# A change to a kernel

A Trainium2 kernel in Tile. Each change is traced through the code before it is run; then its result is given, and at the end why.

## The inputs

From the reference program:

~~~python
D_MODEL = 1024
BATCH = 1
SEQ = 256
DEPTH = 2
N_MIXERS = 4
EPS = 1e-6
Q_BLOCK = 128
CHUNK = 128
MLA_HEADS = 8
MLA_NOPE = 128
MLA_ROPE = 64
MLA_V = 128
MLA_Q_LORA = 384
MLA_KV_LORA = 256
ROPE_THETA = 10000.0
DIFF_HEADS = 8
DIFF_HD = D_MODEL // (2 * DIFF_HEADS)
MLSTM_HEADS = 8
MLSTM_QK = D_MODEL // 2 // MLSTM_HEADS
MLSTM_V = D_MODEL // MLSTM_HEADS
RET_HEADS = D_MODEL // 256
RET_QK = 256
RET_V = 2 * D_MODEL // RET_HEADS
FFN_HIDDEN = 2816
CONV_W = 3
DEPTH_2 = 1
HEAD_DIM = 64
MOBA_HEADS = 8
MOBA_BLOCK = 256
MOBA_TOPK = 3
DSA_HEADS = 8
DSA_MAX_TOPK = 256
IDX_HEADS = 8
IDX_DIM = 64
N_GROUPS = 4
EXPERTS_PER_GROUP = 8
N_EXPERTS = N_GROUPS * EXPERTS_PER_GROUP
EXPERT_TOPK = 2
EXPERT_FF = 512
DISPATCH_BLOCK = 256
Q_CHUNK = 128
RMS_EPS = 1e-6
NEG = -1e30
MOBA_WIDTH = MOBA_HEADS * HEAD_DIM
DSA_WIDTH = DSA_HEADS * HEAD_DIM
IDX_SCALE = (IDX_HEADS * IDX_DIM) ** -0.5
IN_COLS = sum(IN_SIZES)
SPLIT_POINTS = tuple(int(v) for v in np.cumsum(IN_SIZES)[:-1])
def setup_inputs(seed=0):
    out = dict(first_inputs(seed))
    for name, value in second_inputs(seed + 1).items():
        if name != "x":
            out[name + "_2"] = value
    return out
def setup_inputs(seed=0):
    import zlib
    import numpy as np
    out = dict(_drawn_inputs(seed))
    spreads = {}
    factors = {'ffn_conv_b': 3.262,
     'diff_subln_g': 3.859,
     'g_mix_2': 4.96,
     'g_ffn_2': 4.033,
     'b_group_2': 8.0,
     'b_expert_2': 8.0,
     'g_final_2': 2.836}
    for name, (base, spread) in spreads.items():
        noise = np.random.default_rng([zlib.crc32(name.encode()), seed]).standard_normal(out[name].shape)
        drawn = base * np.exp(spread * noise) if base else spread * noise
        out[name] = __import__('jax').numpy.asarray(drawn.astype(out[name].dtype))
    for name, factor in factors.items():
        out[name] = (out[name] * factor).astype(out[name].dtype)
    return out
~~~

## The kernel

This version passes the check below. Parts that the changes do not touch are left out, as marked.

~~~python
import itertools
import math
from contextlib import ExitStack, contextmanager
import numpy as np
import concourse.bass as bass
import concourse.tile as tile
from concourse import mybir
from concourse._compat import with_exitstack
FT = mybir.dt.float32
FR = mybir.dt.float32r
BF = mybir.dt.bfloat16
I32 = mybir.dt.int32
# ... lines 13 to 19 left out
T = 256
# ... lines 21 to 47 left out
class Net:
# ... lines 49 to 55 left out
        self.wp = pool("wp")
# ... lines 57 to 65 left out
    def ps(self, shape=(512,)):
        return self.t(self.pp, (512,), FT, "ps", 8)
    def acc(self):
        return [self.ps() for _ in range(2)]
    def small(self, n, tag=None, dt=FT, bufs=None):
# ... lines 71 to 73 left out
    def wload(self, src, shape):
# ... lines 75 to 77 left out
        t = self.t(self.wp, (n,), FT, "w", self.NW)
# ... lines 79 to 85 left out
    def pair(self, n, pool=None, tag="w", bufs=None):
        return [self.t(pool or self.sw, (n,), FR, tag + z, bufs or self.NS) for z in "hl"]
    def wsplit(self, raw, n, *where, eng=None, later=False):
        hi, lo = self.pair(n, *where)
# ... lines 90 to 96 left out
        self.nc.scalar.activation(v(hi), raw, AF.Copy)
        low = lambda: (eng or self.nc.vector).tensor_sub(v(lo), raw, v(hi).bitcast(FT))
        if later:
            return (hi, lo), low
        low()
        return hi, lo
    def mm3(self, out, a, b, start, stop):
        mm = self.nc.tensor.matmul
        mm(out, a[0], b[0], start=start, stop=False)
        mm(out, a[0], b[1], start=False, stop=False)
        mm(out, a[1], b[0], start=False, stop=stop)
    def bcast(self, pool, src, n=D, tag="gb"):
        t = self.t(pool, (n,), FT, tag, 1)
# ... lines 110 to 160 left out
    def settled(self):
        with ExitStack() as s:
            for x in self.after:
                s.enter_context(self.tc.issue_after(x))
            yield
    def evac(self, ps, hi, lo):
        a = self.nc.scalar.activation(hi, ps, AF.Copy)
        d = self.nc.vector.tensor_sub(lo, ps, hi.bitcast(FT))
        return a.ins, d.ins
    def transposed(self, y, n, hi, lo, b):
        for k0 in range(0, n, 4):
# ... lines 172 to 177 left out
            x = self.evac(pv, sl(hi), sl(lo))
# ... lines 179 to 181 left out
    def gain(self, src, eng=None):
        self.gp = self.t(self.dp, (D,), FT, "gain", 1)
# ... lines 184 to 186 left out
    def gained(self, b, eng):
        w = [self.t(self.np, (512,), FT, f"nu{n}", 2) for n in range(2)]
        for n in range(2):
            if eng[n]:
                sl = slice(n * 512, (n + 1) * 512)
# ... lines 192 to 195 left out
    def diag(self, r):
        dg = self.t(self.np, (128,), FT, "dg", 2)
# ... lines 198 to 204 left out
    def spun(self, w, r):
        self.nc.vector.tensor_scalar(w[0], w[0], r, None, op0=OP.mult)
        self.nc.scalar.activation(w[1], w[1], AF.Copy, scale=r)
# ... lines 208 to 211 left out
    def hi(self, q, xT, b, i):
        return self.nc.scalar.activation(xT[0][:, 4 * i:4 * i + 4, b * 128:(b + 1) * 128], q[i], AF.Copy)
    def lo(self, q, xT, b, i):
        sl = lambda x: x[:, 4 * i:4 * i + 4, b * 128:(b + 1) * 128]
        return self.nc.vector.tensor_sub(sl(xT[1]), q[i], sl(xT[0]).bitcast(FT))
    def both(self, q, xT, b):
        for i in range(2):
            a, d = self.hi(q, xT, b, i), self.lo(q, xT, b, i)
        self.after = [x.ins for x in (self.pool_ins, a, d)]
    def first(self, gnext):
        nc = self.nc
        xT = self.xt()
        with self.phase("np") as self.np, self.ordered():
# ... lines 225 to 227 left out
            for b in range(2):
                for i, p in enumerate(self.halves(self.h[:, b])):
                    self.square(p, s[b], i)
                self.rstd_begin(s[b])
                dg.append(self.diag(self.rstd_end(s[b])))
                w.append(self.gained(b, ((nc.gpsimd, nc.gpsimd), (nc.vector, nc.vector))[b]))
# ... lines 234 to 238 left out
    def finish(self, accs, g, gnext, work, steady=True):
        nc, v, h = self.nc, self.nc.vector, self.h
        sl = [slice(0, 512), slice(512, 1024)]
# ... lines 242 to 247 left out
        with self.ordered():
            sa, sh, u = [[self.small(8) for _ in range(2)] for _ in range(2)] + [[[None, None], [None, None]]]
            def mul(b, n):
                u[b][n] = self.t(self.np, (512,), FT, f"nu{n}", 2)
# ... lines 252 to 277 left out
            for i in range(2):
                self.hi(q0, xT, 0, i)
# ... lines 280 to 283 left out
            for i in range(2):
                self.lo(q0, xT, 0, i)
# ... lines 286 to 293 left out
            for i in range(2):
                a = self.hi(q1, xT, 1, i)
                early(xT, 1, i, 0)
                d = self.lo(q1, xT, 1, i)
                early(xT, 1, i, 1)
            self.after = [x.ins for x in (self.pool_ins, a, d)]
# ... lines 300 to 309 left out
    def out_mm(self, ks, bs=(0, 1), ns=(0, 1)):
# ... lines 311 to 314 left out
        for b in bs:
            for n in ns:
                for k in ks:
                    a = [x[:, k, b * 128:(b + 1) * 128] for x in aT]
                    self.mm3(accs[b][n], a, [x[:, n * 512:(n + 1) * 512] for x in pieces[k]], k == 0, k == 7)
# ... lines 320 to 342 left out
    def setup(self):
        nc = self.nc
        self.tiles, self.head, self.begun = [], None, None
        self.eps = self.small(1, "eps", bufs=1)
        nc.gpsimd.memset(self.eps, EPS)
        keep = lambda shape, tag, dt=FT: self.t(self.cp, shape, dt, tag, 1)
# ... lines 349 to 351 left out
        self.h = self.t(self.hp, (2, D), FT, "h", 1)
# ... lines 353 to 355 left out
        c = self.t(self.cp, (C_PM,), FT, "consts", 1)
        nc.sync.dma_start(c, self.ins["consts"][:, :C_PM])
        nc.sync.dma_start(self.h[:, 1], xv[:, 1])
        self.dense = self.t(self.dp, (C_N - C_COS,), FT, "dense", 1)
# ... lines 360 to 365 left out
    def pipe(n, *stages, drain=()):
        state = {}
        for t in range(n + len(stages) - 1):
            if 0 <= t - n < len(drain):
                drain[t - n]()
            for lag, stage in enumerate(stages):
                if 0 <= t - lag < n:
                    state[t - lag] = stage(t - lag, state.get(t - lag))
    def late_consts(self):
        raw = self.t(self.lp, (2, 128), FT, "raw", 1)
        for t, at, n in ((raw.rearrange("p a b -> p (a b)"), C_TRI, 256), (self.dense, C_COS, C_N - C_COS)):
            self.nc.sync.dma_start(t, self.ins["consts"][:, at:at + n])
        self.nc.gpsimd.tensor_copy(self.ranks, raw)
    def A(self, shape, tag, dt=FT, bufs=1):
        return self.t(self.ap, shape, dt, tag, bufs)
    def zeroed(self, tag):
        z = self.A((T,), "rw", bufs=2)
        out = [self.pair(T, self.ap, f"{tag}{j}", 1) for j in range(2)]
        self.nc.gpsimd.memset(z, 0.0)
        for j in range(2):
            r = slice(64 * (1 - j), 64 * (1 - j) + 64)
# ... lines 387 to 389 left out
    def rope_split(self, ps, out):
        v = self.nc.vector
        u = self.A((T,), "ru")
        def put(w):
            v.tensor_add(u, u, w)
            for j, (hi, lo) in enumerate(out):
                r = slice(64 * j, 64 * j + 64) if len(out) > 1 else slice(0, 128)
                self.nc.scalar.activation(hi[r], u[r], AF.Copy)
                v.tensor_sub(lo[r], u[r], hi[r].bitcast(FT))
        return self.rope_from(ps, u, True, put)
    def rope_from(self, ps, out, later=False, put=None):
        nc = self.nc
        u = out
        w = self.A((T,), "rw", bufs=2)
        nc.scalar.activation(u, ps, AF.Copy)
        for q in range(4):
            a, b = 32 * q, 32 * (q ^ 1)
            nc.scalar.activation(w[a:a + 32], ps[b:b + 32], AF.Copy)
        nc.gpsimd.tensor_mul(u, u, self.cos)
        nc.gpsimd.tensor_mul(w, w, self.sin)
        if put:
            return lambda: put(w)
# ... lines 412 to 414 left out
    def mla_begin(self):
        nc = self.nc
        w = lambda n: self.ins[n][0]
        t = [self.t(self.wp, (4096,), FT, "w", self.NW) for _ in range(2)]
# ... lines 419 to 427 left out
    def mla_split(self, j, *where):
        out = []
        for i, n in ((0, 768), (1, 640)):
            raw = self.lat_w[i][:, j * n:(j + 1) * n]
            hi, lo = where[i] if len(where) > i else self.pair(n)
            self.nc.scalar.activation(hi, raw, AF.Copy)
            self.nc.vector.tensor_sub(lo, raw, hi.bitcast(FT))
            out.append((hi, lo))
        self.lat[j] = out
    def mla(self, xT):
        nc, ins, A = self.nc, self.ins, self.A
        w = lambda n: ins[n][0]
        tu, tq = self.mla_w
        gq, gk = self.gl
        for g in self.gl:
            nc.gpsimd.tensor_scalar(g, g, -0.5, None, op0=OP.mult)
        with self.phase("mla") as self.ap:
            cq = [A((3, T), f"cq{i}", FR) for i in range(2)]
            ck = [A((2, T), f"ck{i}", FR) for i in range(2)]
            kr = self.zeroed("kr")
            accs = [self.acc() for _ in range(2)]
            def latent(b, ks, parts=(0, 1)):
                for k in ks:
                    a = [x[:, k, b * 128:(b + 1) * 128] for x in xT]
                    for i in parts:
                        n = (384, 320)[i]
                        self.mm3(accs[b][i][:, :n], a, [x[:, k % 2 * n:(k % 2 + 1) * n] for x in self.lat[k // 2][i]], k == 0, k == 7)
            for j in range(2):
                if j:
                    self.mla_split(j)
                for b in range(2):
                    latent(b, (2 * j, 2 * j + 1))
            big = [A((2048,), t, FR).rearrange("p (z n) -> p z n", z=2) for t in ("kn", "v")]
            part = lambda x, n: [x[:, z, :n] for z in range(2)]
            self.mla_split(2, part(A((2048,), "vl", FR).rearrange("p (z n) -> p z n", z=2), 768))
            self.mla_split(3, part(big[0], 768), part(big[1], 640))
            kvp = {}
            def kv_split(q, k):
                kvp[q, k], low = self.wsplit(tu[:, k * 2048 + q * 1024:k * 2048 + (q + 1) * 1024], 1024, later=True)
                return low
            kv_split(0, 0)()
            kv_low = kv_split(0, 1)
            pkr = self.ps()
            ys = A((2048,), "knl").rearrange("p (b n) -> p b n", b=2)
            yr = [A((T,), "qrh", bufs=2) for _ in range(2)]
            yq = [A((2 * T,), "P", bufs=2) for _ in range(2)]
            class Norm:
                def __init__(n, i):
                    n.i, n.w, n.g = i, (384, 256)[i], (gq, gk)[i]
                    n.y = [ys[:, b, :n.w] if i else yq[b][:, :n.w] for b in range(2)]
                    n.p = [accs[b][i][:, :n.w] for b in range(2)]
                    n.s = self.small(2)
                def square(n, b):
                    nc.scalar.activation(n.y[b], n.p[b], AF.Square, accum_out=n.s[:, b:b + 1], scale=math.sqrt(384 / n.w))
                def root(n):
                    v = nc.vector
                    x, r, n.y1, t = [self.small(2) for _ in range(4)]
                    nc.scalar.activation(r, n.s, AF.Sqrt, scale=1.0 / 384.0, bias=self.eps)
                    v.tensor_scalar(x, n.s, 1.0 / 384.0, EPS, op0=OP.mult, op1=OP.add)
                    v.reciprocal(n.y1, r)
                    v.tensor_mul(t, n.y1, n.y1)
                    v.tensor_mul(t, t, x)
                    v.scalar_tensor_tensor(n.y1, t, -3.0, n.y1, op0=OP.add, op1=OP.mult)
                    for b in range(2):
                        v.scalar_tensor_tensor(n.y[b], n.p[b], n.y1[:, b:b + 1], n.g, op0=OP.mult, op1=OP.mult)
            def rope_rows(b):
                z = yr[b].rearrange("p (w z c d) -> p w z c d", w=2, z=2, c=2)
                src = accs[b][1][:, 256:320].rearrange("p (c d) -> p c d", c=2)
                for j in range(2):
                    nc.scalar.activation(z[:, 0, j], src, AF.Copy)
                    for c in range(2):
                        nc.scalar.activation(z[:, 1, j, c], src[:, 1 - c], AF.Copy)
            def turned_kv(b):
                r = self.transposed(ys[:, b, :256], 2, ck[0], ck[1], b)
                for w in range(2):
                    nc.tensor.transpose(pkr[:, w * T + b * 128:w * T + (b + 1) * 128], yr[b][:, w * 128:(w + 1) * 128], self.ident)
                return r
            def turned_q(b):
                return self.transposed(yq[b], 3, cq[0], cq[1], b)
            def value(q, b):
                p = self.ps()
                for k in range(2):
                    wv = [x.rearrange("p (h c) -> p h c", h=4)[:, :, 128:] for x in kvp[q, k]]
                    self.mm3(p.rearrange("p (h c) -> p h c", h=4), [x[:, k, b * 128:(b + 1) * 128] for x in ck], wv, k == 0, k == 1)
                return p
            def key(q, hh):
                p = self.ps()
                for k in range(2):
                    self.mm3(p[:, :T], [x[:, hh * 256:hh * 256 + 128] for x in kvp[q, k]], [x[:, k, :] for x in ck], k == 0, k == 1)
                self.evac(p[:, :T], *[x[:, 4 * q + hh] for x in kn])
            def value_out(q, b):
                self.evac(value(q, b), *[x[:, b, q * 512:(q + 1) * 512] for x in v])
            for b in range(2):
                latent(b, range(4, 8), (1,))
            def rope_keys():
                v = nc.vector
                u, w = A((T,), "ru"), A((T,), "rw", bufs=2)
# ... lines 525 to 539 stand in the diff
                nkv.square(1)
                nkv.root()
                kv_low()
                for b in range(2):
                    rope_rows(b)
                latent(0, range(4, 8), (0,))
# ... lines 546 to 552 stand in the diff
                first, lows = zip(*rope_weights(0, 0, True))
                kn = [x.rearrange("p (h t) -> p h t", h=8) for x in self.split_tiles(2048, "kn")]
                v = [x.rearrange("p (b d) -> p b d", b=2) for x in self.split_tiles(2048, "v")]
                value_out(0, 0)
                for hh in range(3):
                    key(0, hh)
                turned_q(0)
# ... lines 560 to 591 stand in the diff
                sc = self.ps().rearrange("p (b k) -> p b k", b=2)
                for b in range(2):
                    bs = slice(b * 128, (b + 1) * 128)
                    self.mm3(sc[:, b], [x[:, bs] for x in qn], [x[:, hd] for x in kn], True, False)
                    self.mm3(sc[:, b], [x[:, bs] for x in qr], kr[hd % 2], False, True)
                mx = self.small(2)
                nc.vector.reduce_max(mx, sc, axis=AX.X)
                nc.vector.tensor_scalar(mx, mx, -scale, None, op0=OP.mult)
                pb = A((2, T), "P", bufs=2)
                sm = self.small(2)
                for b in range(2):
                    nc.scalar.activation(pb[:, b], sc[:, b], AF.Exp, scale=scale, bias=mx[:, b:b + 1], accum_out=sm[:, b:b + 1])
                rc = self.small(2)
                self.positive = sm[:, 0:1]
                nc.vector.reciprocal(rc, sm)
                for b in range(2):
                    nc.vector.tensor_scalar(pb[:, b], pb[:, b], rc[:, b:b + 1], None, op0=OP.mult)
                if hd == 0:
                    value_out(1, 0)
                    for hh in range(4):
                        key(1, hh)
                    value_out(1, 1)
                return [pb[:, b] for b in range(2)]
            def values(hd, pT):
                po = self.ps()[:, :T]
                for kb in range(2):
                    self.mm3(po, [x[:, kb, hd * 128:(hd + 1) * 128] for x in v], [x[:, kb] for x in pT], kb == 0, kb == 1)
                self.evac(po, oT[0][:, hd], oT[1][:, hd])
            step = lambda k: lambda: self.out_step(k)
            self.out_begin(oT, w("mla_w_o"))
            self.pipe(8, project, scores, lambda hd, pb: self.att_T(pb, True), values, drain=(step(0), step(1), step(2)))
        return self.proj_out(self.to_ffn(ins["norm_g"][0, 1], ins["norm_g"][1, 0]))
    def split_tiles(self, n, tag, bufs=1):
        return [self.A((n,), tag + x, FR, bufs) for x in ("", "l")]
    def att_T(self, pr, split=False):
        pt = self.ps().rearrange("p (k q) -> p k q", k=2)
        for b in range(2):
            for kb in range(2):
                self.nc.tensor.transpose(pt[:, kb, b * 128:(b + 1) * 128], pr[b][:, kb * 128:(kb + 1) * 128], self.ident)
        if split:
            pT = self.pair(2 * T, self.ap, "PT", 2)
            self.evac(pt.rearrange("p k q -> p (k q)"), *pT)
            return [x.rearrange("p (k q) -> p k q", k=2) for x in pT]
        pT = self.A((2, T), "PT", bufs=2)
        self.nc.scalar.activation(pT, pt, AF.Copy)
        return pT
    def bproj(self, out, w, xT, sl=slice(0, T), ks=range(8)):
        for k in ks:
            self.mm3(out[:, sl], [x[:, k * 128:(k + 1) * 128] for x in w], [x[:, k, sl] for x in xT], k == 0, k == 7)
    def aproj_part(self, p, pc, xT, b, ks):
        for k in ks:
            a = [x[:, k, b * 128:(b + 1) * 128] for x in xT]
            self.mm3(p[b], a, [x[:, (k % 2) * 512:(k % 2 + 1) * 512] for x in pc[k // 2]], k == 0, k == 7)
    def aproj_head(self, t, n=3):
        with self.settled():
            pc = [self.wsplit(t[0][:, j * 1024:(j + 1) * 1024], 1024) for j in range(n)]
        def early(xT, b, i, lo):
            self.begun = self.begun or (self.acc(), pc)
            for k in range(4 * i, min(4 * i + 4, 2 * n)):
                for j in range(2 - lo):
                    w = pc[k // 2][j][:, (k % 2) * 512:(k % 2 + 1) * 512]
                    self.nc.tensor.matmul(self.begun[0][b], xT[lo][:, k, b * 128:(b + 1) * 128], w, start=k + j + lo == 0, stop=False)
        return [t], early
    def aproj(self, tw, xT, out):
        split = lambda j: self.wsplit(tw[:, j * 1024:(j + 1) * 1024], 1024)
        if self.begun:
            p, pc = self.begun
            self.begun = None
        else:
            p, pc = self.acc(), []
        for j in range(len(pc), 4):
            with self.settled():
                pc.append(split(j))
            for b in range(2):
                self.aproj_part(p, pc, xT, b, (2 * j, 2 * j + 1))
        for b in range(2):
            self.nc.vector.tensor_copy(out(b), p[b])
    def chunk(self, tw, n, c):
        return self.wsplit(tw[:, :8 * n].rearrange("p (k n) -> p k n", k=8)[:, :, c * 128:(c + 1) * 128], 1024)
    def diff_head(self):
# ... lines 672 to 678 left out
        nc, ins, A = self.nc, self.ins, self.A
# ... lines 680 to 685 left out
    def diff_heads(self, xT, wq, scale, lag):
        nc, ins, A = self.nc, self.ins, self.A
        with self.phase("diff") as self.ap:
# ... lines 689 to 703 left out
            oT, cur = [], {}
            def project(hd, _):
                q, hh = hd // 4, hd % 4
                if hh == 0:
                    cur["k"] = self.wload(wq[:, :, 1024 + q * 512:1024 + (q + 1) * 512], (8, 512))[0]
                    cur["q"] = self.wload(wq[:, :, q * 512:(q + 1) * 512], (8, 512))[0]
                p = self.ps()[:, :T]
                self.bproj(p, self.chunk(cur["k"], 512, hh), xT)
                kp = A((T,), "kp", bufs=KB)
                nc.scalar.activation(kp, p, AF.Copy)
                p = self.ps()[:, :T]
                self.bproj(p, self.chunk(cur["q"], 512, hh), xT)
                qq = A((T,), "dq", bufs=KB)
                nc.scalar.activation(qq, p, AF.Copy)
                bias = A((2, T), "bias", bufs=2)
                with self.settled():
                    nc.gpsimd.tensor_scalar(bias, self.const(C_DIST, 512).rearrange("p (b k) -> p b k", b=2), -(2.0 ** -(hd + 1)) / scale, None, op0=OP.mult)
                return qq, kp, bias
            def weigh(hd, st):
# ... lines 723 to 725 left out
                for b in range(2):
                    for j in range(2):
                        r = slice(64 * j, 64 * j + 64)
                        nc.tensor.matmul(sc2[j][:, b], qq[r, b * 128:(b + 1) * 128], kp[r], start=True, stop=True)
                for b in range(2):
# ... lines 731 to 738 left out
                    pa.append((s, sm, rc))
# ... lines 740 to 748 left out
            group = {hd: (g, n) for g, n in ((0, 3), (3, 3), (6, 2)) for hd in range(g, g + n)}
            def values(hd, pT):
                g, n = group[hd]
                if hd == g:
                    cur[g] = A((2, n, 128), f"o{n}"), self.small(8)
                o, s8 = cur[g]
                po = self.ps()[:, :T].rearrange("p (b d) -> p b d", b=2)
                for b in range(2):
                    for kb in range(2):
                        nc.tensor.matmul(po[:, b], pT[:, kb, b * 128:(b + 1) * 128], v[:, kb, hd * 128:(hd + 1) * 128], start=kb == 0, stop=kb == 1)
                nc.scalar.activation(o[:, :, hd - g], po, AF.Copy)
                for b in range(2):
                    j = self.t(self.dp, (512,), BF, "junk", 1)
                    i = b * n + hd - g
                    nc.scalar.activation(j[:, :128], o[:, b, hd - g], AF.Square, accum_out=s8[:, i:i + 1])
            def normed(g):
                o, s8 = cur[g]
# ... lines 766 to 769 left out
            def put(p, at):
                hi, lo = [at(x) for x in oT]
                a = nc.scalar.activation(hi, p, AF.Copy, scale=sg)
                d = nc.vector.scalar_tensor_tensor(lo, p, sg, hi.bitcast(FT), op0=OP.mult, op1=OP.subtract)
                return a.ins, d.ins
            def turn(g):
                if g == 0:
                    oT[:] = self.xt()
                o, n = cur[g][0], group[g][1]
                for b in range(2):
# ... lines 780 to 782 left out
                    self.after = put(p[:, :n * 128].rearrange("p (h t) -> p h t", h=n), lambda x: x[:, g:g + n, b * 128:(b + 1) * 128])
# ... lines 784 to 823 left out
    def group_scores(self, q, k):
        mm = self.nc.tensor.matmul
        scs = [self.ps() for _ in range(4)]
        for b in range(2):
            for f in range(2):
                for h in range(4):
                    r = slice(32 * h, 32 * h + 32)
                    mm(scs[h][:, 128 * b:128 + 256 * b], q[f][r, b * 128:(b + 1) * 128], k[f][r, :128 * (b + 1)], start=f == 0, stop=f == 1)
        return scs
    def masked_softmax(self, scs, mask, last):
        nc, A = self.nc, self.A
        scale = 0.125
        seg = (slice(0, 128), slice(128, 384))
        mx, sm, rc = self.small(4), self.small(4), self.small(4)
        ss = []
        for j in range(2):
# ... lines 840 to 843 left out
            ss.append(s)
# ... lines 845 to 850 left out
        for j in range(2):
            for b in range(2):
# ... lines 853 to 856 left out
                else:
                    nc.scalar.activation(x, x, AF.Copy, scale=rc[:, i:i + 1])
        return ss
    def masked_T(self, ss):
        out = []
        for s in ss:
# ... lines 863 to 866 left out
            self.nc.scalar.activation(pT, pt[:, :384], AF.Copy)
            out.append(pT)
        return out
    def masked_values(self, pTs, v, pr, oT):
        po = self.ps()
        for j in range(2):
            cs = slice((2 * pr + j) * 64, (2 * pr + j + 1) * 64)
            r = slice(64 * j, 64 * j + 64)
            self.nc.tensor.matmul(po[r, 0:256], v[:, 0, cs], pTs[j][:, 0:256], start=True, stop=False)
            self.nc.tensor.matmul(po[r, 128:256], v[:, 1, cs], pTs[j][:, 256:384], start=False, stop=True)
        self.evac(po[:, :T], oT[0][:, pr], oT[1][:, pr])
    def hyb(self, xT):
        with ExitStack() as heads:
            op = heads.enter_context(self.phase("heads", side="right"))
# ... lines 881 to 884 left out
            with self.phase("mix") as mp:
# ... lines 886 to 888 left out
                heads.close()
# ... lines 890 to 893 left out
    def rope_halves(self, u):
        g = self.nc.gpsimd
        w = [self.A((T,), "rw", bufs=4) for _ in range(2)]
# ... lines 897 to 904 left out
    def hyb_heads(self, xT, oTs):
        nc, A, load = self.nc, self.A, self.hyb_load
        wi = self.ins["w_in_2"][0].rearrange("(k p) n -> p k n", p=128)
        with self.phase("hatt") as self.ap:
            for a in (0, 64):
                nc.gpsimd.tensor_scalar(self.sin[a:a + 32], self.sin[a:a + 32], -1.0, None, op0=OP.mult)
            def chunk(tw, g, f, u):
                p = self.ps()[:, :T]
                self.bproj(p, self.half_chunk(tw, g, f), xT)
                nc.scalar.activation(u, p, AF.Copy)
            vs, tws, qi = [], [], []
            kps = [A((T,), f"hk{i}") for i in range(4)]
            def value_proj(c):
                v = A((2, 512), "hv", bufs=2)
                self.aproj(load(c, 512), xT, lambda b: v[:, b])
                vs.append(v)
            value_proj(1024)
            tw = load(3072, 512)
            for g in range(2):
# ... lines 924 to 927 left out
                qi.append(u)
            tw = self.wload(wi[:, :, 3584:3656], (8, 72))[1]
            hi, lo = self.pair(1024)
            cols = lambda x: x.rearrange("p (k n) -> p k n", k=8)
            for a, b, c, d in ((0, 72, 0, 72), (72, 128, 8, 64)):
                nc.scalar.activation(cols(hi)[:, :, a:b], tw[:, :, c:d], AF.Copy)
                nc.vector.tensor_sub(cols(lo)[:, :, a:b], tw[:, :, c:d], cols(hi)[:, :, a:b].bitcast(FT))
            p = self.ps()[:, :T]
            self.bproj(p, (hi, lo), xT)
            wiT = A((T,), "wiT")
            nc.scalar.activation(wiT[64:72], p[64:72], AF.Copy, scale=IDX_SCALE)
            ki = [A((T,), f"ki{f}") for f in range(2)]
            for f in range(2):
                for h in range(4):
                    nc.scalar.activation(ki[f][32 * h:32 * h + 32], p[32 * f:32 * f + 32], AF.Copy)
            self.rope_halves(ki)
            wiv = A((2, 8), "wiv")
            def index_weights():
# ... lines 946 to 948 left out
                nc.scalar.activation(wiv.rearrange("p b h -> p (b h)"), p[:, :16], AF.Copy)
# ... lines 950 to 952 left out
            seg = (slice(0, 128), slice(128, 384))
            def index(b):
                nk = 128 * (b + 1)
                pj = [self.ps() for _ in range(4)]
                for g in range(2):
                    for f in range(2):
                        for h in range(4):
                            r = slice(32 * h, 32 * h + 32)
# ... lines 961 to 984 left out
            def first(b):
                index(b)
                weighted(b, 0)
            aside = {(0, 1): [index_weights], (1, 1): [lambda: first(0)], (2, 0): [lambda: weighted(0, 1)],
                     (2, 1): [lambda: first(1)], (3, 0): [lambda: weighted(1, 1)]}
            points = [(i, f) for i in range(3, 7) for f in range(2)]
            for b in range(2):
                for r in range(9):
                    n = len(points) - b
                    aside.setdefault(points[b + r * n // 9], []).append(lambda b=b, r=r: select(b, r))
            def project(i):
                g, isq = divmod(i, 2)
                z = g // 2
                cq, ck, cv = ((0, 512, 1024), (1536, 2048, 2560))[z]
                if i % 4 == 0:
                    if z:
                        value_proj(cv)
                    tws.append((load(ck, 512), load(cq, 512)))
# ... lines 1003 to 1010 left out
            def gate(m, z):
                if (m, z) == (0, 0):
                    self.gates_load(0)
                if z == 0:
                    self.pg.append(self.ps().rearrange("p (z t) -> p z t", z=2))
# ... lines 1016 to 1031 left out
    def gates_load(self, half):
        nc, w = self.nc, lambda n: self.ins[n + "_2"][0]
        self.tg = [self.hyb_load(3656 + z * 1024 + half * 512, 512) for z in range(2)]
        tpp = self.t(self.wp, (4096,), FT, "w", self.NW)
        self.tp = [tpp[:, z * 2048:(z + 1) * 2048] for z in range(2)]
        for z, n in enumerate(("w_proj_a", "w_proj_b")):
            nc.sync.dma_start(self.tp[z].rearrange("p (k n) -> p k n", k=4), w(n)[:, half * 512:(half + 1) * 512].rearrange("(k p) n -> p k n", p=128))
    def hyb_gates(self, xT, oTs, mixT):
        nc, A = self.nc, self.A
        with self.phase("hout") as self.ap:
            for half in range(2):
# ... lines 1043 to 1046 left out
                for z in range(2):
                    for m in todo:
                        if z == 0:
                            self.pg.append(self.ps().rearrange("p (z t) -> p z t", z=2))
                        self.bproj(self.pg[m][:, z], self.chunk(tg[z], 512, m), xT)
                for m in range(4):
# ... lines 1053 to 1058 left out
                    for z in range(2):
                        pc = self.wsplit(tp[z].rearrange("p (k n) -> p k n", k=4)[:, :, m * 128:(m + 1) * 128], 512)
                        for k in range(4):
                            self.mm3(pp[:, z], [x[:, k * 128:(k + 1) * 128] for x in pc], [x[:, k, :] for x in oTs[z]], k == 0, k == 3)
                    nc.vector.tensor_mul(sg, sg, pp)
                    nc.gpsimd.tensor_add(sg[:, 0], sg[:, 0], sg[:, 1])
                    self.evac(sg[:, 0], mixT[0][:, half * 4 + m], mixT[1][:, half * 4 + m])
    def router_load(self, pool):
        nc = self.nc
        w = lambda n: self.ins[n + "_2"][0]
        wr, br = self.router = self.t(pool, (8, 36), FT, "wr", 1), self.t(pool, (36,), FT, "br", 1)
        with nc.allow_non_contiguous_dma(reason="router weights"):
            nc.sync.dma_start(wr[:, :, 0:4], w("w_group").rearrange("(k p) n -> p k n", p=128))
            nc.sync.dma_start(wr[:, :, 4:36], w("w_expert").rearrange("(k p) n -> p k n", p=128))
# ... lines 1073 to 1075 left out
    def to_moe(self):
        nc, v, h = self.nc, self.nc.vector, self.h
        N = lambda shape, tag, dt=FT, bufs=1: self.t(self.np, shape, dt, tag, bufs)
        w = lambda n: self.ins[n + "_2"][0]
        ys = [N((D,), f"y{b}") for b in (1, 0)][::-1]
        wr, br = self.router
# ... lines 1082 to 1104 left out
        def go(accs, work):
# ... lines 1106 to 1111 left out
            def turned(b, n):
# ... lines 1113 to 1116 left out
                nc.scalar.activation(yT[b, n], p.rearrange("p (k t) -> p k t", k=4), AF.Copy)
            def logits(b, n):
                for k in range(4):
                    nc.tensor.matmul(lp[:, b * 36:(b + 1) * 36], yT[b, n][:, k], wr[:, 4 * n + k], start=(n, k) == (0, 0), stop=(n, k) == (1, 3))
            ss = [self.small(8) for _ in range(2)]
            def half(b, n):
                sl = slice(n * 512, (n + 1) * 512)
# ... lines 1124 to 1132 left out
            def scaled(b):
                rs.append(self.rstd_end(ss[b], True))
# ... lines 1135 to 1137 left out
            def high(b, n):
                yk, hi, _ = part(b, n)
                nc.scalar.activation(hi, yk, AF.Copy)
            def low(b, n, eng):
                yk, hi, lo = part(b, n)
                eng.tensor_sub(lo, yk, hi.bitcast(FT))
# ... lines 1144 to 1148 left out
            with self.in_order():
# ... lines 1150 to 1155 left out
                low(0, 0, v)
# ... lines 1157 to 1162 left out
                low(0, 1, nc.gpsimd)
# ... lines 1164 to 1170 left out
                low(1, 0, nc.gpsimd)
# ... lines 1172 to 1183 left out
                low(1, 1, v)
# ... lines 1185 to 1212 left out
    def spill(self, key):
        v = self.nc.vector
        for r in range(2):
            v.tensor_scalar(key[:, r], self.rp[:, 64:96], 64.5 + 128 * r, None, op0=OP.is_gt)
        kv = key.rearrange("p r e -> p (r e)")
# ... lines 1218 to 1228 left out
    def wtile(self):
        where = SLOTS[self.wi % len(SLOTS)]
        self.wi += 1
        pool, tag, bufs = {"e": (self.mw0, "mw", 2), "w": (self.wp, "w", self.NW)}.get(where) or (self.mwa[int(where)], "mw", 1)
        return self.t(pool, (4096,), FT, tag, bufs)
# ... lines 1234 to 1252 left out
    def product(self, h3, hid, r, cs=slice(0, 4)):
# ... lines 1254 to 1259 left out
    def row_scales(self, dg):
# ... lines 1261 to 1266 left out
        self.rb = self.t(self.ex, (T,), FT, "rb", 1)
        self.nc.scalar.activation(self.rb, p, AF.Copy)
    def turn(self, hid, hT, pt, cs=(0, 4)):
# ... lines 1270 to 1272 left out
        self.nc.scalar.activation(hT[:, a:b].rearrange("p c s -> p (c s)"), pt[:, a * 128:b * 128], AF.Copy)
# ... lines 1274 to 1276 left out
    def fetch(self, n):
        for _ in range(n):
            self.ahead.append(self.wslot(*self.order.pop(0)))
# ... lines 1280 to 1289 left out
    def pairs(self, ps):
        nc, v, io, accs = self.nc, self.nc.vector, self.io, self.accs
        mm = nc.tensor.matmul
        A = lambda shape, tag, dt=FT, bufs=1: self.t(self.ep, shape, dt, tag, bufs)
# ... lines 1294 to 1302 left out
        def gated(g, oh):
            og = A((2, 4, 64), "og")
            for b in range(2):
                nc.gpsimd.tensor_mul(og[:, b], oh[:, b].bitcast(FT), spread(self.gate, b, g))
            return og
        def gather(oh, xg, k0):
# ... lines 1309 to 1315 left out
            nc.scalar.activation(xg[:, k0:k0 + 2], p, AF.Copy)
# ... lines 1317 to 1327 left out
        def slots(q, og):
# ... lines 1329 to 1331 left out
            GT, gs, r = self.t(self.ex, (T,), FR, "GT", 2), self.small(1, "gs", bufs=2), self.t(self.ex, (1,), FT, "rg", 2)
# ... lines 1333 to 1336 left out
        def down(hT, wt, n, gs, last):
# ... lines 1338 to 1343 left out
            nc.scalar.activation(ys[0][n], p, AF.Copy, scale=gs)
            v.scalar_tensor_tensor(ys[1][n], p, gs, ys[0][n].bitcast(FT), op0=OP.mult, op1=OP.subtract)
# ... lines 1346 to 1349 left out
        before, now = None, None
# ... lines 1351 to 1355 left out
        for p in ps:
# ... lines 1357 to 1370 left out
            if p == 15:
# ... lines 1372 to 1375 left out
                halves = slice(0, 2), slice(2, 4)
# ... lines 1377 to 1402 left out
    def overflow(self):
        nc, tc = self.nc, self.tc
        n = nc.values_load(self.ni[0:1, 0:1], min_val=0, max_val=7)
        A = lambda shape, tag, dt=FT, bufs=1: self.t(self.ep, shape, dt, tag, bufs)
        own = A((2, 4, 64), "oh", FR), A((2, 4, 64), "og"), A((8, 256), "xg"), A((4, 128), "hid"), A((4, 128), "hT")
        wt, ps = [self.wtile() for _ in range(3)], [self.ps() for _ in range(4)]
# ... lines 1409 to 1411 left out
    def overflowing(self, wt, ps, oh, og, xg, hid, hT):
# ... lines 1413 to 1428 left out
        for b in range(2):
            v.tensor_scalar(ohv[:, b], io, rs[:, b:b + 1], None, op0=OP.is_equal)
            v.tensor_scalar(ogv[:, b], ohv[:, b].bitcast(FT), gs[:, b:b + 1], None, op0=OP.mult)
# ... lines 1432 to 1462 left out
    def final_gain(self):
# ... lines 1464 to 1470 left out
        for n in range(2):
            p = self.ps()
            nc.tensor.matmul(p, one, g[:, n * 512:(n + 1) * 512], start=True, stop=True)
            nc.scalar.activation(self.gp[:, n * 512:(n + 1) * 512], p, AF.Copy)
    def final(self, accs):
# ... lines 1476 to 1483 left out
        def scaled(b, r):
            nc.scalar.activation(y[:, b, 0], y[:, b, 0], AF.Copy, scale=r)
# ... lines 1486 to 1500 left out
    def moe_all(self):
        with ExitStack() as more:
            open_ = lambda name: more.enter_context(self.phase(name))
            first, self.ep = open_("moe0"), open_("moe")
            self.mwa = [first] + [open_(f"moe{i}") for i in range(1, 4)]
# ... lines 1506 to 1514 left out
    def ffn(self, i, xT, gnext):
        nc, ins, A = self.nc, self.ins, self.A
        wd = ins["ffn_w_down"][i].rearrange("(m p) n -> p m n", p=128)
        accs = [self.acc() for _ in range(2)]
        with self.phase("ffn") as self.ap, self.phase("ffnn") as self.np:
# ... lines 1520 to 1525 left out
            def down(m, b, hT, pd, ns=(0, 1)):
                for n in ns:
                    self.mm3(accs[b][n], [x[:, b * 128:(b + 1) * 128] for x in hT], [x[:, n * 512:(n + 1) * 512] for x in pd], m == 0, m == 21)
# ... lines 1529 to 1540 left out
            for m0 in range(0, 22, 4):
# ... lines 1542 to 1547 left out
                for mm in range(ng):
# ... lines 1549 to 1571 left out
                    self.evac(ge, hT[0], hT[1])
                    last.append((m, hT, td[:, mm * D:(mm + 1) * D]))
# ... lines 1574 to 1586 left out
def kernel_body(ctx, tc, ins, out, stop=None):
# ... lines 1588 to 1591 left out
    with net.phase("hp", side="right") as net.hp, net.phase("dp", side="right") as net.dp, net.phase("sw", side="right") as net.sw:
# ... lines 1593 to 1596 left out
        x = net.first(gn[0, 2])
# ... lines 1598 to 1630 left out
~~~

## The check

Each version is built for the chip and then run in the instruction-level simulator with its race detector on. The run must end, and the outputs must be finite and agree with the reference within bounds. A version can fail by a data race, a semaphore race, a deadlock, NaN or inf, wrong values, a read of memory that it has not written, or a refusal by the build. The simulator fills memory that was never written with NaN and refuses most reads of bytes that still belong to an earlier tile. Tile gives a tile its slot at its first write; tiles of one tag take their slots in the order in which the code first writes them, while other ready work may be reordered; a deadlock over slots is found when the kernel is built.

## Change 1, to the kernel above

~~~diff
--- before.py
+++ after.py
@@ -525,15 +525,30 @@
                 v.tensor_mul(u, pkr[:, :T], self.cos)
                 v.tensor_mul(w, pkr[:, T:], self.sin)
                 v.tensor_add(u, u, w)
-                for j, (hi, lo) in enumerate(kr):
-                    r = slice(64 * j, 64 * j + 64)
-                    nc.scalar.activation(hi[r], u[r], AF.Copy)
-                    v.tensor_sub(lo[r], u[r], hi[r].bitcast(FT))
+                def put():
+                    for j, (hi, lo) in enumerate(kr):
+                        r = slice(64 * j, 64 * j + 64)
+                        nc.scalar.activation(hi[r], u[r], AF.Copy)
+                        v.tensor_sub(lo[r], u[r], hi[r].bitcast(FT))
+                return put
             cur = {}
             def rope_weights(q, pr, later=False):
                 tv = tq[q][:, :2304].rearrange("p (k h c) -> p k h c", k=3, h=4)
                 return [self.wsplit(tv[:, :, 2 * pr:2 * pr + 2, c], *where, later=later) for c, where in
                         ((slice(128, 192), (384, self.ap, "r", 1)), (slice(0, 128), (768,)))]
+            def query_rope(wr):
+                qr = self.pair(T, self.ap, "qr", 2)
+                p = self.ps()[:, :T]
+                for k in range(3):
+                    self.mm3(p, [x[:, k * 128:(k + 1) * 128] for x in wr], [x[:, k, :] for x in cq], k == 0, k == 2)
+                return qr, self.rope_split(p, [qr])
+            def query(hd):
+                p = self.ps()[:, :T]
+                for k in range(3):
+                    self.mm3(p, [x[:, k * 256 + hd % 2 * 128:k * 256 + (hd % 2 + 1) * 128] for x in cur["nope"]], [x[:, k, :] for x in cq], k == 0, k == 2)
+                qn = self.pair(T, self.ap, "qn", 2)
+                self.after = self.evac(p, *qn)
+                return qn
             nkv, nq = Norm(1), Norm(0)
             with self.ordered():
                 nkv.square(0)
@@ -546,7 +561,7 @@
                 latent(1, range(4, 7), (0,))
                 nq.square(0)
                 turned_kv(0)
-                self.after = turned_kv(1)
+                turned_kv(1)
                 latent(1, (7,), (0,))
                 nq.square(1)
                 nq.root()
@@ -560,32 +575,31 @@
                 turned_q(1)
                 for low in lows:
                     low()
-                rope_keys()
+                key(0, 3)
+                value_out(0, 1)
+                put_keys = rope_keys()
+                qr, rope = query_rope(first[0])
+                put_keys()
+                cur["nope"] = first[1]
+                heads = [(query(0), qr)]
+                low = kv_split(1, 0)
+                rope()
+                low()
+                heads.append((query(1), qr))
+                kv_split(1, 1)()
                 self.table(AF.Exp)
-            key(0, 3)
-            value_out(0, 1)
             scale = 192 ** -0.5
             oT = self.xt()
             def project(hd, _):
-                q, pr, jj = hd // 4, hd // 2 % 2, hd % 2
-                if jj == 0:
+                if hd < 2:
+                    return heads[hd]
+                rope = lambda: None
+                if hd % 2 == 0:
                     with self.settled():
-                        wr, cur["nope"] = rope_weights(q, pr) if hd else first
-                    qr = self.pair(T, self.ap, "qr", 2)
-                    p = self.ps()[:, :T]
-                    for k in range(3):
-                        self.mm3(p, [x[:, k * 128:(k + 1) * 128] for x in wr], [x[:, k, :] for x in cq], k == 0, k == 2)
-                    cur["qr"] = qr
-                    rope = self.rope_split(p, [qr])
-                p = self.ps()[:, :T]
-                for k in range(3):
-                    self.mm3(p, [x[:, k * 256 + jj * 128:k * 256 + (jj + 1) * 128] for x in cur["nope"]], [x[:, k, :] for x in cq], k == 0, k == 2)
-                qn = self.pair(T, self.ap, "qn", 2)
-                self.evac(p, *qn)
-                if jj == 0:
-                    rope()
-                if hd < 2:
-                    kv_split(1, hd)()
+                        wr, cur["nope"] = rope_weights(hd // 4, hd // 2 % 2)
+                    cur["qr"], rope = query_rope(wr)
+                qn = query(hd)
+                rope()
                 return qn, cur["qr"]
             def scores(hd, st):
                 qn, qr = st
~~~

### Trace

1. Hunks in order.
 - Hunk 1a: the key split at the end of `rope_keys` becomes a closure `put`, which is returned. It touches `kr`, and tile `u` (tag "ru").
 - Hunk 1b: new helpers `query_rope(wr)` (tag "qr" 2 bufs, one "ps" bank, `rope_split`) and `query(hd)` (one bank, tag "qn" 2 bufs, sets `self.after`).
 - Hunk 2: `self.after = turned_kv(1)` loses its assignment.
 - Hunk 3a: inside `with self.ordered()`, `key(0, 3)`, `value_out(0, 1)`, `rope_keys()`, `query_rope(first[0])`, `put_keys()`, `query(0)`, `kv_split(1, 0)`, `rope()`, `low()`, `query(1)` and `kv_split(1, 1)()` are emitted before the table switch.
 - Hunk 3b: `project` returns `heads[hd]` for hd 0 and 1, and calls the helpers for 2 to 7.

2. Names. `cur["nope"]` is set to `first[1]` before `query(0)` reads it. For hd 0 and 1 `cur["qr"]` is not read, since `return heads[hd]` leaves first. hd = 2 is even and sets `cur["qr"]`; hd = 3 reads it, with `rope = lambda: None`. hd = 7 reads the pair from hd = 6. `kn` is assigned before any `key` call, and `value_out(0, 0)` already follows it. No name is read unset.

3. Indices. `query(0)` takes columns `k*256 : k*256+128` of a 768-wide piece and `query(1)` takes `k*256+128 : k*256+256`; k = 2 ends at 768. `query_rope` takes `k*128` up to 384 from the "r" pair of 384. Both match the removed code with `jj = hd % 2`. The last trip, `rope_weights(7//4...)`, never runs for odd hd; hd = 6 gives q = 1, pr = 1, as before.

4. Are the weights ready? `first, lows = zip(*rope_weights(0, 0, True))` writes the high parts, and `for low in lows: low()` writes the low parts before `query_rope(first[0])`. `turned_q(1)` comes before as well, so `cq` is whole. These are closed by the emission order and Tile's dependencies.

5. Ring "w" in the split pool, bufs `NS`. First-write order is kvp[0,0], kvp[0,1], first nope, kvp[1,0], kvp[1,1], then the hd 2 nope: the same order as before. Reads of kvp[0,*] end at `value_out(0, 1)`, which now precedes `kv_split(1, 0)`. Reads of the first nope end at `query(1)`, and kvp[1,*] is read in `scores(0)` at t = 1, ahead of `project(2)` at t = 2. The value of `NS` is left out, but each reused slot's readers precede the reuse. With three slots, kvp[1,0] takes the slot of kvp[0,0] and kvp[1,1] that of kvp[0,1].

6. Tag "qn", 2 bufs: `query(0)` and `query(1)` fill both. `query(2)` at t = 2 needs the slot of head 0, whose reads are the `scores(0)` matmuls at t = 1. Tag "qr", 2 bufs: head pair 0 takes one and head pair 2 the other. Head pair 4, in `project(4)` at t = 4, reuses the first, whose last read is `scores(1)` at t = 2. These lifetimes do not cross.

7. PSUM. `query_rope`'s bank is read only by the activations in `rope_from`, emitted at once. `query`'s bank is read by its `evac`. `pkr` is read by the two multiplications in `rope_keys`. ScalarE and VectorE reads there are fp32, and GpSimd touches only SBUF. Nothing illegal appears.

8. Tag "ru". `rope_keys` opens `u, w = A((T,), "ru"), A((T,), "rw", bufs=2)`. `def A(self, shape, tag, dt=FT, bufs=1)` gives "ru" one slot in `self.ap`. The key tile's first write is `v.tensor_mul(u, pkr[:, :T], self.cos)`. Its last reads were inside `rope_keys`; now they sit in `put`: `nc.scalar.activation(hi[r], u[r], AF.Copy)` and `v.tensor_sub(lo[r], u[r], ...)`. Does another "ru" tile begin before these?

9. The emission order is `put_keys = rope_keys()`, then `qr, rope = query_rope(first[0])`, then `put_keys()`. `query_rope` calls `self.rope_split(p, [qr])`, which does `u = self.A((T,), "ru")`: same pool, same tag, one slot. It enters `rope_from(ps, u, True, put)`, whose first write is immediate: `nc.scalar.activation(u, ps, AF.Copy)`. Only the final add and split are deferred in `rope`. So the query tile's first write is emitted while four readers of the key tile (two on ScalarE, two on VectorE) are still to come.

10. The waits for that. The query `u` activation on ScalarE needs the only "ru" slot, and a tile is released after all its accessors. Those include the ScalarE copies in `put_keys()`, emitted after it. Could ScalarE run the `put_keys()` copies first? Outside an ordered region other ready work may pass a stalled first write. Here all of it is within `with self.ordered()`. Its body is left out; by its name, and by the hand-placed `kv_low()`, `lows` and `low()` inside the region, it likely keeps ScalarE's instructions in written order. Under that order the ScalarE sequence is: query `u` copy (needs the slot), four `w` copies, then the key `hi` copies (which free the slot). This is a cycle: the first needs the release, the release needs the `hi` copies, and they stand behind the first.

11. Does "rw" do the same? It has 2 bufs. The key `w` is last read by `v.tensor_add(u, u, w)`, still inside `rope_keys`, so the query `w` obtains a slot. The next "rw" is in `project(2)`, after `rope()`. It closes. Later, `rope()` runs in the same `project` call as its `query_rope`, so "ru" lifetimes cross only at this one place.

12. `self.after` now comes from `query`'s `evac`, which returns `.ins` items as `turned_kv` did through `transposed`; `settled` in `project(2)` has valid predecessors. `kr` is read in `scores(0)`, after `put_keys()`. Neither adds a fault.

13. Weighing. Only the "ru" overlap fails to close. It does not corrupt data, since Tile withholds the slot; it shows as a slot deadlock, which is found at build time. The remaining doubt is whether the unseen `ordered` strictly fixes engine order; if it were only a preference, the `put_keys()` copies could pass and the version would run. The forecast is a deadlock between the query `u` copy and the deferred key split.

Verdict before the run: it deadlocks (chance of passing: 12 in 100).

### Result

The version deadlocked.

~~~text
DeadlockException: Deadlock detected!
Tile ru_111_514 (needed by I-516, InstActivation from kernel.py::404) is waiting for a slot of tag 'ru' of pool 'mla' (bufs=1); all of that tag's slots are held by ru_106_497.
Tile w_273_1235 (needed by I-1236, InstDMACopy from kernel.py::84) is waiting for a slot of tag 'w' of pool 'wp' (bufs=5); all of that tag's slots are held by w_126_571, w_127_573, w_18_114, w_20_120, w_21_122.
If the tiles on a line above must be live at the same time, raise bufs= for their tag or give some of them another tag.
  line 1641, in kernel: with _tile.TileContext(nc) as tc:
~~~

## Trying a fix

Steps 8 to 10 hold: ru_106_497 is the key tile kept for `put_keys()`, and ru_111_514 is the query tile whose ScalarE copy I-516 wants the single slot. The `wp` line, w_273_1235, is likely a follow-on. The repair must free "ru" at the key add.

~~~diff
--- before.py
+++ after.py
@@ -525,10 +525,10 @@
                 v.tensor_mul(u, pkr[:, :T], self.cos)
                 v.tensor_mul(w, pkr[:, T:], self.sin)
-                v.tensor_add(u, u, w)
+                v.tensor_add(w, u, w)
                 def put():
                     for j, (hi, lo) in enumerate(kr):
                         r = slice(64 * j, 64 * j + 64)
-                        nc.scalar.activation(hi[r], u[r], AF.Copy)
-                        v.tensor_sub(lo[r], u[r], hi[r].bitcast(FT))
+                        nc.scalar.activation(hi[r], w[r], AF.Copy)
+                        v.tensor_sub(lo[r], w[r], hi[r].bitcast(FT))
                 return put
             cur = {}
~~~

The key sum now lives in the "rw" tile, so the "ru" tile ends at the add, before `query_rope`. Of the two "rw" slots the key sum holds one and the query product the other; the next "rw" tile comes in `project(2)`, after both readers. No space is added and the values stay equal. The risk left is a second deadlock over the "w" tags, in code partly left out, which the first may hide. Chance of passing: 87 in 100.

The patched version passed the check.

The pass confirms that the first message is gone and no second deadlock stood behind it; the "wp" line went with it, as guessed. It was not run on a chip. The patch cures the fault for the check and keeps the deferral: only the key sum's tile changes, and no added wait shows. "The repair must free "ru" at the key add" is too strong: the message itself offers `bufs=` or another tag.

## Why change 1 failed

The rule is that Tile frees a slot only after all accessors of its tile, so on a one-slot tag the last reader of one tile has to be able to run before the first write of the next. It comes from Tile's releases, and the message confirms the holder. Before the change `rope_keys` made its split copies itself, ahead of any `rope_split`, so the two "ru" tiles never overlapped. That the written order is kept likely comes from `ordered`, whose body is left out.

On a chip. The build stops while the instructions are being ordered, so no program exists and nothing reaches a chip.

The trace in hindsight. Step 9 decided it, and step 10 closed the cycle; both hold. Step 10 rested on the left-out body of `ordered`, and step 13 kept that doubt; the result settles that the copies did not pass the stalled write. Step 5 reasoned about the split pool's "w" ring without the value of `NS`; the message's "w" is that of pool "wp" with five slots, a different ring. The passing run of the patched version, which keeps the order of step 5, shows no deadlock in either ring. Step 11, that "rw" does not block, agrees with the message, which names no "rw" tile. Its count also carries the patch: with the key sum in one "rw" slot until `put_keys()`, the second slot is left for the query.

To carry over. When a change defers a tile's last reads into a closure inside an ordered region, check each call placed between, helpers included, for a first write to the same pool and tag, and count the slots of that tag.
